# A change to a kernel

A Trainium2 kernel in raw Bass. Each change is traced through the code before it is run; then its result is given, and at the end why.

## The inputs

From the reference program:

~~~python
D_MODEL = 1024
BATCH = 1
SEQ = 512
DEPTH = 1
DEC_BATCH = 8
DEC_SEQ = 4
PAST_LEN = 512
PAGE_SIZE = 128
MIX_WIDTH = D_MODEL
HG_HEADS = 4
HG_DIM = (MIX_WIDTH // 2) // HG_HEADS
HG_WIDTH = HG_HEADS * HG_DIM
HG_CHUNK = 32
MB_HEADS = 8
MB_DIM = (MIX_WIDTH - HG_WIDTH) // MB_HEADS
MB_WIDTH = MB_HEADS * MB_DIM
MB_BLOCK = 256
MB_TOPK = 3
MB_QBLK = 64
IN_WIDTHS = (HG_WIDTH, HG_WIDTH, HG_WIDTH, HG_WIDTH, MB_WIDTH, MB_WIDTH, MB_WIDTH)
IN_PROJ = sum(IN_WIDTHS)
MEM_LEN = 256
XA_HEADS = 4
XA_DIM = D_MODEL // XA_HEADS
N_GROUPS = 4
EXP_PER_GROUP = 8
N_EXPERTS = N_GROUPS * EXP_PER_GROUP
EXP_TOPK = 2
D_EXPERT = D_MODEL
MOE_BLK = 128
RMS_EPS = 1e-6
kernel_name = 'hymba_hgrn2_moba_hmoe_step'
~~~

The reference program's inputs, by name, type and shape:

~~~text
x_prompt: float32 [1, 512, 1024]
x_sample: float32 [8, 4, 1024]
state_hgrn: float32 [1, 8, 4, 128, 128]
cache_moba_k: float32 [1, 40, 128, 8, 64]
cache_moba_v: float32 [1, 40, 128, 8, 64]
cache_mem_k: float32 [1, 8, 256, 4, 256]
cache_mem_v: float32 [1, 8, 256, 4, 256]
page_table: int32 [8, 4]
mem_prompt: float32 [1, 256, 1024]
g_mix: float32 [1, 1024]
w_in: float32 [1, 1024, 3584]
hg_lb: float32 [2, 512]
hg_norm: float32 [1, 128]
w_out: float32 [1, 1024, 1024]
g_cross: float32 [1, 1024]
g_mem: float32 [1, 1024]
w_xq: float32 [1, 1024, 1024]
w_xk: float32 [1, 1024, 1024]
w_xv: float32 [1, 1024, 1024]
w_xo: float32 [1, 1024, 1024]
g_ffn: float32 [1, 1024]
w_grp: float32 [1, 1024, 4]
b_grp: float32 [1, 4]
w_exp: float32 [1, 1024, 32]
b_exp: float32 [1, 32]
w1: float32 [1, 32, 1024, 1024]
w3: float32 [1, 32, 1024, 1024]
w2: float32 [1, 32, 1024, 1024]
g_final: float32 [1024]
~~~

## The kernel

This version passes the check below. Parts that the changes do not touch are left out, as marked.

~~~python
from contextlib import ExitStack
import numpy as np
import concourse.bass as bass
from concourse import mybir
F32 = mybir.dt.float32
U32 = mybir.dt.uint32
I32 = mybir.dt.int32
ACT = mybir.ActivationFunctionType
ALU = mybir.AluOpType
AX = mybir.AxisListType.X
P = 128
D = 1024
KC = D // P
SEQ = 512
NT = SEQ // P
NB, NQ = 8, 4
NS = NB * NQ
TOK = SEQ + NS
TILES = [(i, P) for i in range(NT)] + [(NT, NS)]
# ... lines 20 to 24 left out
PAST = NPG * PAGE
# ... lines 26 to 28 left out
NE = NG * EPG
# ... lines 30 to 34 left out
NEG = -1e30
def constants():
# ... lines 37 to 60 left out
    sb = np.full((P, PAST + 2 * NS), NEG)
    sb[:, :PAST] = -slope[:, None] * (PAST + q[:, None] - np.arange(PAST)[None])
    for g in range(2):
        for k in range(NS):
            ok = (k // NQ == 4 * g + b) & (k % NQ <= q)
            sb[:, PAST + NS * g + k] = np.where(ok, -slope * (q - k % NQ), NEG)
    c["c_sbias"] = sb
# ... lines 68 to 73 left out
OUTS = [("y_prompt", (1, SEQ, D)), ("y_sample", (NB, NQ, D)), ("hg_prompt", (1, 1, HG, HD, HD)),
# ... lines 75 to 79 left out
WBLOCKS = [("w_in", IN[n], n) for n in ("mk", "hf", "hq", "mq", "mv", "hg", "hi")] + \
# ... lines 81 to 83 left out
WPOS = {n: i for i, (_, _, n) in enumerate(WBLOCKS)}
LAST_HALF = [NT] + list(range(NT))
X1_HALF = [0, 1, 2, 3, NT]
CROSS_ORDER = [("XS", 0), ("XS", 1), ("XPT", 0), ("XS", 2), ("XOT", 0), ("XPT", 1), ("XS", 3), ("XOT", 1),
# ... lines 88 to 94 stand in the diff
    jobs = []
    def add(eng, *name):
        jobs.append((name, eng))
    def turned(what, tiles):
        for i, _ in tiles:
            add("A", what, i, 0)
            add("V", what, i, 1)
    def all_of(eng, what, numbers=range(5)):
        for n in numbers:
# ... lines 104 to 107 left out
    for i, _ in TILES:
        turned("hT", TILES[i:i + 1])
# ... lines 110 to 112 left out
    add("A", "hf", "rows")
    all_of("A", "hf")
    add("A", "hq", "rows")
    all_of("V", "hq")
    add("A", "mq", "rows")
# ... lines 118 to 131 left out
    turned("memT", TILES[:MT])
# ... lines 133 to 149 left out
    def keys_turned(what, b, engines="AVAV"):
        for c in range(4):
            add(engines[c], what, b, c)
    keys_turned("KT", 0, "AAAA")
    keys_turned("KT", 1)
    add("A", "o", NT)
# ... lines 156 to 163 stand in the diff
    add("V", "x1", 0, 2)
    keys_turned("KT", 4)
    add("A", "Pt", 0)
    add("V", "Ptn", 0)
    keys_turned("KT", 5)
    add("A", "Os", 0)
    add("V", "x1", 0, 3)
    keys_turned("KT", 6)
    add("V", "OsT", 0)
    keys_turned("KT", 7)
# ... lines 174 to 188 left out
    def first_half(what, samples):
        for i, _ in TILES:
# ... lines 191 to 198 left out
    add("A", "xq", 0, "rows")
    add("V", "xq", 0, 3)
    add("A", "xq", 0, 4)
    add("A", "xq", 1, "rows")
# ... lines 203 to 233 left out
class Banks:
    def __init__(self, nc, psum, sem):
        self.psum = psum
# ... lines 237 to 263 left out
        self.sem, self.n = sem, 0
# ... lines 265 to 270 left out
def step_kernel(nc, a):
    with ExitStack() as ctx:
        def sb(name, shape, dt=F32):
            return ctx.enter_context(nc.sbuf_tensor(name, shape, dt))
        def sem(name):
            return ctx.enter_context(nc.semaphore(name))
        ring = sb("ring", [P, 12, 2, D])
        r_x = sb("r_x", [P, 5 * D])
        r_h = sb("r_h", [P, KC * TOK])
        r_mix = sb("r_mix", [P, KC * TOK])
        r_c = sb("r_c", [P, 16 * TOK])
        spare = sb("spare", [P, 2 * D])
        gain = spare[:, 0:D]
        ident = sb("ident", [P, P])
        maskd = spare[:, D:D + SEQ]
        early = sb("early", [P, 2400])
        masks = sb("masks", [P, NS])
        bsel = sb("bsel", [P, NB])
        gcol = sb("gcol", [P, 2, KC])
        mvs = spare[0:NS, D + SEQ:2 * D]
        srows = sb("srows", [P, P])
        before = sb("before", [P, P])
        ones = sb("ones", [P, P])
        iota = sb("iota", [P, P])
        tokid = sb("tokid", [P, 5])
        steps = sb("steps", [P, 8])
        lbl = sb("lbl", [P, 2, HG])
# ... lines 298 to 306 stand in the diff
        dl = sb("dl", [P, HG, NCH + NB])
        stat = sb("stat", [P, 4, 2 * NT])
        table = sb("table", [P, NBLK // 2], U32)
        atts = sb("atts", [P, HG * NS])
        slot_tok = sb("slot_tok", [P, NBLK])
        slot_gate = sb("slot_gate", [P, NBLK])
        ovi = sb("ovi", [1, 1 + XBLK], I32)
        gates = sb("gates", [P, 2, 5])
        psum_t = ctx.enter_context(nc.psum_tensor("psum", [P, 8, 512], F32))
        psum = [psum_t[:, n, :] for n in range(8)]
        tok_rows = nc.dram_tensor("tok_rows", [TOK, D], F32, kind="Internal").ap()
# ... lines 318 to 332 left out
        xr = part(r_x, 0, 5, D)
        hT = part(r_h, 0, KC, TOK)
        mixT = part(r_mix, 0, KC, TOK)
        hn = [part(r_c, D * n, D) for n in range(2)]
# ... lines 337 to 419 left out
        sel = [part(early, TOK * (1 + u), TOK) for u in range(2)]
# ... lines 421 to 429 left out
        ys = [part(r_c, 3072 + 512 * n, 512) for n in range(2)]
        he = [part(r_c, 8 * TOK + 512 * n, 512) for n in range(2)]
        h2 = [part(r_c, 8 * TOK + 1024 + 512 * n, 512) for n in range(2)]
        late_ys = [part(r_c, 6400 + 512 * u, 512) for u in range(2)]
        late_sel = [part(r_c, 6400 + 1024 + TOK * u, TOK) for u in range(2)]
        yout = [part(r_c, at, D) for at in (0, D, 2 * D, 8 * TOK, 8 * TOK + D)]
        J = Banks(nc, psum, sem)
        x_in = [sem(f"x{i}_in") for i in range(5)]
        gain0_in, gain_in = sem("gain0_in"), sem("gain_in")
        const_in = sem("const_in")
        ident_in = sem("ident_in")
        w_in = [sem(f"wslot{n}_in") for n in range(2)]
# ... lines 442 to 444 left out
        k_in = [sem(f"k{n}_in") for n in range(3)]
        v_in = sem("v_in")
        xk_in = [sem(f"xk{n}_in") for n in range(3)]
        xv_in = sem("xv_in")
        xr_in = [sem(f"xr{n}_in") for n in range(2)]
        rtw_in = sem("router_weights_in")
        rooted = sem("rooted")
        normed = sem("normed")
# ... lines 453 to 459 left out
        qx_done = sem("qx_done")
# ... lines 461 to 463 left out
        xr_new = sem("xr_new")
        first_in = {n: sem(f"moe_first_w{n}_in") for n in (2, 3)}
# ... lines 466 to 470 left out
        sel_made, sum_full, sum_free = sem("selections_made"), sem("sums_full"), sem("sums_free")
        late_sel_made, late_sum_full, late_sum_free = (sem(f"late_{n}") for n in ("selections_made", "sums_full", "sums_free"))
        out_mk, out_mv, out_s, out_memv = (sem(f"out_{n}") for n in ("mk", "mv", "s", "memv"))
        out_memk = [sem(f"out_memk{n}") for n in range(2)]
        out_s0 = [sem(f"out_s0_{n}") for n in range(2)]
# ... lines 476 to 481 stand in the diff
        up_exp, up_free = sem("up_exp"), sem("up_free")
        ht_full, ht_free = sem("ht_full"), sem("ht_free")
        y_free = sem("y_free")
        dve_moe = sem("dve_moe_steps")
        fin_out = sem("fin_out")
# ... lines 487 to 494 left out
        y_rows = a["y_prompt"].rearrange("b (i p) d -> p (b i) d", p=P)
        y_samp = a["y_sample"].rearrange("b t d -> (b t) d")
        def rows(i):
            return P if i < NT else NS
        def tok(i):
            return slice(P * i, P * i + rows(i))
        last = {"hf": ("hf", 4), "hq": ("hq", 4), "mk": ("mk", 4), "mq": ("mq", 4), "mv": ("mv", 4),
                "hi": ("hi", 4), "hg": ("hg", 4)}
        for n in range(2):
            last[f"o{n}"] = ("x1", n, NT)
            last[f"xk{n}"] = ("mem", n, 1)
            last[f"xv{n}"] = ("mem", 2 + n, 1)
            last[f"xq{n}"] = ("xq", n, 4)
            last[f"xo{n}"] = ("x2", n, (NT, LAST_HALF[-1])[n])
        w_moe = [a["w1"][0], a["w3"][0], a["w2"][0]]
        def moe_place(p):
            if p in (2, 3):
                return part((r_h, r_mix)[p - 2], 0, 4, D)
            q = p if p < 2 else p - 2
            return ring[:, 2 * q:2 * q + 2, :, :].rearrange("p a b n -> p (a b) n")
# ... lines 515 to 521 left out
        pairs_of_rows = {2: (part(r_c, 2048, 2, D), part(spare, 0, 2, D)),
                         3: (part(r_c, 8 * TOK, 2, D), part(r_c, 8 * TOK + 2 * D, 2, D))}
        def first_row(r, kk):
            return pairs_of_rows[r][kk // 2][:, kk % 2, :]
        def reused(j, c):
            return not isinstance(j, int) or 2 * j + c >= 2
        def moe_chunk(r, e):
            m, q = (r % 2, r // 2) if r < 4 else (2, r - 4)
            return w_moe[m][e][512 * q:512 * (q + 1), :].rearrange("(p a) n -> p a n", a=4)
        def load_pages(eng, pages, dst, pool_name, b, s):
            for j in range(NPG):
                src = a[pool_name][0][bass.ds(pages[b][j], 1)].rearrange("a r h d -> (a r) (h d)")
                eng.dma_start(dst[:, j, :], src).then_inc(s, 16)
        @block.sync
        def _(sp):
            for i in range(NT):
                sp.dma_start(xr[:, i, :], x_rows[:, i, :]).then_inc(x_in[i], 16)
                if i == 0:
                    sp.dma_start(gain[:, :], a["g_mix"].to_broadcast([P, D])).then_inc(gain0_in, 16)
            sp.dma_start(xr[0:NS, NT, :], x_samp).then_inc(x_in[NT], 16)
            def weights(tag):
                n = WPOS[tag]
                name, col, _ = WBLOCKS[n]
                if n >= 2:
                    J.wait_filled(sp, *last[WBLOCKS[n - 2][2]])
                src = a[name][0].rearrange("(k p) n -> p k n", p=P)[:, :, 512 * col:512 * (col + 1)]
                if tag == "mk":
                    sp.dma_start(wslot[n % 2][:, 0:KC // 2, :], src[:, 0:KC // 2, :]).then_inc(w_first_in, 16)
                    sp.dma_start(wslot[n % 2][:, KC // 2:, :], src[:, KC // 2:, :]).then_inc(w_in[n % 2], 16)
                    return
                sp.dma_start(wslot[n % 2], src).then_inc(w_in[n % 2], 16)
# ... lines 553 to 569 left out
            sp.wait_ge(qx_done, 1)
# ... lines 571 to 579 left out
            J.wait_filled(sp, "KT", 0, 3)
            key_pages(3)
            J.wait_filled(sp, "KT", 1, 3)
# ... lines 583 to 585 left out
            for b in (5, 6, 7):
                J.wait_filled(sp, "KT", b - 3, 3)
# ... lines 588 to 602 left out
            for r in range(2, 6):
                sp.dma_start(moe_place(r + 2), moe_chunk(r, int(r < 4))).then_inc(wm_in[r + 2], 16)
            sp.wait_ge(out_mv, 32)
            sp.wait_ge(out_memv, 16)
            for n in range(2):
                sp.dma_start(pairs_of_rows[2][n], moe_chunk(2, 0)[:, 2 * n:2 * n + 2, :]).then_inc(first_in[2], 16)
            J.wait_filled(sp, "XOsT", 1, 1)
            sp.dma_start(moe_place(3), moe_chunk(1, 1)).then_inc(wm_in[3], 16)
            def slot_of(half):
                J.wait_filled(sp, *last[f"xo{half}"])
                r = WPOS[f"xo{half}"] % 2
                sp.dma_start(moe_place(r), moe_chunk(r, 0)).then_inc(wm_in[r], 16)
            def behind_output(i):
                J.wait_filled(sp, "x2", 1, i)
                sp.dma_start(first_row(3, i), moe_chunk(3, 0)[:, i, :]).then_inc(first_in[3], 16)
# ... lines 618 to 624 left out
            sp.dma_start(moe_place(2), moe_chunk(0, 1)).then_inc(wm_in[2], 16)
            def up_first(b, n):
                for r in range(2):
                    p = up_block(n, r) % 8
                    if n == 2 and isinstance(b, int):
# ... lines 630 to 632 left out
                    sp.dma_start(moe_place(p), moe_chunk(r, b + n)).then_inc(wm_in[p], 16)
            def up_second(b, n):
                for r in range(2, 4):
                    p = up_block(n, r) % 8
                    sp.wait_ge(up_used, 4 * b + (4 * n - 5 + r))
                    sp.dma_start(moe_place(p), moe_chunk(r, b + n)).then_inc(wm_in[p], 16)
            def down_weights(b, n):
                for q in range(2):
# ... lines 641 to 643 left out
                    sp.dma_start(moe_place(p), half).then_inc(wm_in[p], 16)
# ... lines 645 to 651 left out
            down_weights(NE - 4, 1)
            up_first(NE - 4, 3)
            up_second(NE - 4, 3)
            down_weights(NE - 4, 2)
# ... lines 656 to 666 stand in the diff
                            ex = sp.value_load(ovi[0:1, bass.ds(2 * j + (u + 1), 1)], min_val=0, max_val=NE - 1)
# ... lines 668 to 676 stand in the diff
            for n, (buf, name) in enumerate(CONSTS):
                if n == 1:
                    pool.wait_ge(x_in[NT], 16)
                full = buf[:, :] if len(buf.shape) == 2 else buf[:, :, :].rearrange("p a b -> p (a b)")
# ... lines 681 to 685 left out
            pool.wait_ge(normed, 5)
# ... lines 687 to 689 left out
            pool.dma_start(gain[:, :], a["g_mem"].to_broadcast([P, D])).then_inc(gain_in, 16)
# ... lines 691 to 694 left out
            pool.wait_ge(normed, 7)
            pool.dma_start(gain[:, :], a["g_cross"].to_broadcast([P, D])).then_inc(gain_in, 16)
# ... lines 697 to 700 left out
            for n in range(2):
                pool.wait_ge(out_s0[n], 16)
                pool.dma_start(xr[:, 2 * n:2 * n + 2, :], x_rows[:, 2 * n:2 * n + 2, :]).then_inc(xr_in[n], 16)
            pool.wait_ge(out_s, 16)
            pool.dma_start(xr[0:NS, NT, :], x_samp).then_inc(xr_in[1], 16)
# ... lines 706 to 733 left out
            pool.dma_start(gain[:, :], a["g_final"].to_broadcast([P, D])).then_inc(gain_in, 16)
            for c in range(2, NE // 2):
                gather(c)
            pool.wait_ge(ov_routed, 1)
# ... lines 738 to 743 stand in the diff
            st = Steps(a_step)
            def rstd_root(n, src, width, out_junk):
                r = src.shape[0]
                st.did(act.activation(out_junk, src, ACT.Square, accum_out=ss[0:r, n:n + 1]))
                st.settle(act)
                act.activation(y0[0:r, n:n + 1], ss[0:r, n:n + 1], ACT.Abs_reciprocal_sqrt, scale=1.0 / width, bias=EPS)\
                    .then_inc(rooted, 1)
            def norm_root(n, src, junk=None):
                r = src.shape[0]
                rstd_root(n, src, D, hn[n % 2][0:r, :] if junk is None else junk)
            def evac(out, *name, view=None):
                J.wait_filled(act, *name)
                src = J.bank(*name)
                J.empties(act.activation(out, view(src) if view else src, ACT.Copy), *name)
            def sample_rows(*what):
                evac(srows[:, :], *what, "rows", view=lambda s: s[:, 0:P])
            def turned(what, i):
                evac(hT[:, 0:4, tok(i)], what, i, 0,
                     view=lambda s: s.rearrange("p (k t) -> p k t", k=4)[:, :, 0:rows(i)])
            def rows_evac(dst, what, i):
# ... lines 764 to 767 left out
                for n in range(4):
                    ins = act.activation(dst[0:NS, P * n:P * (n + 1)], J.bank(what, i)[NS * n:NS * (n + 1), 0:P], ACT.Copy)
                J.empties(ins, what, i)
            for i, r in TILES:
# ... lines 772 to 774 left out
                norm_root(i, xr[0:r, i, :])
# ... lines 776 to 848 left out
            for i, r in TILES:
                J.wait_filled(act, "hg", i)
                out, src = (gh[:, i, :], J.bank("hg", i)) if i < NT else (ghs, J.bank("hg", i)[:, 0:P])
                act.activation(out, src, ACT.Exp, scale=-1.0).then_inc(exped, 1)
# ... lines 853 to 872 left out
            def head_squares(i):
                J.wait_filled(act, "o", i)
                act.wait_ge(o_gated, i + 1)
                src = J.bank("o", i)
# ... lines 877 to 886 left out
            def probs(p, n):
                act.wait_ge(s_share, 2 * NT * p + n + 1)
                x = pb[n % 2][n // 2]
                act.activation(x, x, ACT.Copy, scale=stat[:, 3, n:n + 1]).then_inc(s_prob, 1)
# ... lines 891 to 933 left out
            act.activation(hy0[:, 0:NT, :], hss[:, 0:NT, :], ACT.Abs_reciprocal_sqrt, scale=1.0 / HD, bias=EPS).then_inc(o_root, 1)
# ... lines 935 to 937 left out
            def keys_turned(b):
                if b >= 2:
                    act.wait_ge(sc_full, b // 2)
                for c in (range(4) if b == 0 else (0, 2)):
                    evac(kT[b % 2][:, c, :], "KT", b, c)
# ... lines 943 to 957 left out
            act.activation(hy0[:, NT, 0:1], hss[:, NT, 0:1], ACT.Abs_reciprocal_sqrt, scale=1.0 / HD, bias=EPS).then_inc(o_root, 1)
# ... lines 959 to 1052 left out
            for n, i in enumerate(LAST_HALF):
                x, y, row = xr[0:rows(i), i, :], slice(12 + n, 13 + n), hn[n % 2][0:rows(i), :]
# ... lines 1055 to 1057 left out
                st.did(act.activation(row, x, ACT.Square, accum_out=ss[0:rows(i), y]))
                turned("h3T", i)
                st.settle(act)
                act.activation(y0[0:rows(i), y], ss[0:rows(i), y], ACT.Abs_reciprocal_sqrt, scale=1.0 / D, bias=EPS)\
                    .then_inc(rooted, 1)
                act.wait_ge(scaled, n + 1)
                st.did(act.activation(row, x, ACT.Copy, scale=nt[0:rows(i), 2, y]))
                st.settle(act)
                act.dma_start(tok_rows[P * i:P * i + rows(i), :], row).then_inc(rows_out[n % 2], 16)
# ... lines 1067 to 1069 left out
            def rows_turned(j):
                act.wait_ge(xt_full, j + 1)
                for k in range(4):
                    ins = act.activation(xT[:, 4 + k, :], psum[1][:, P * k:P * (k + 1)], ACT.Copy, scale=gcol[:, 1, 4 + k:5 + k])
                ins.then_inc(xt_free, 1)
            def gate_exp(j, c):
# ... lines 1076 to 1078 left out
                    act.wait_ge(up_free, 2 * j + (c - 1))
                act.activation(he[u], psum[2 + 2 * u], ACT.Exp, scale=-1.0).then_inc(up_exp, 1)
            def down(j, c, late=False):
                u = c % 2
# ... lines 1083 to 1089 stand in the diff
                gate_exp(j, 1)
                rows_turned(j + 1)
                down(j, 0)
            rows_turned(0)
# ... lines 1094 to 1099 left out
            act.wait_ge(ov_routed, 1)
            n_ov = act.value_load(ovi[0:1, 0:1], min_val=0, max_val=XBLK)
            gate_exp(NE // 2 - 1, 0)
            down(NE // 2 - 1, -1)
# ... lines 1104 to 1109 stand in the diff
                        rows_turned(j)
# ... lines 1111 to 1120 stand in the diff
            act.wait_ge(out_memk[0], 16)
            act.wait_ge(out_memk[1], 16)
            act.wait_ge(out_memv, 16)
            act.wait_ge(out_s0[0], 16)
            act.wait_ge(out_s0[1], 16)
        @block.vector
        def _(dve):
# ... lines 1128 to 1131 left out
            def evac(out, *name, view=None):
                J.wait_filled(dve, *name)
                src = J.bank(*name)
                J.empties(dve.tensor_copy(out, view(src) if view else src), *name)
# ... lines 1136 to 1140 left out
            def norm_scale(n, src, out):
                r = src.shape[0]
                dve.wait_ge(rooted, n + 1)
                y = refined(y0[0:r, n:n + 1], ss[0:r, n:n + 1], D, [nt[0:r, k, n:n + 1] for k in range(3)], 1)
                dve.scalar_tensor_tensor(out=out, in0=src, scalar=y, in1=gain[0:r, :], op0=ALU.mult, op1=ALU.mult)\
                    .then_inc(normed, 1)
            def turned(what, i):
                evac(hT[:, 4:8, tok(i)], what, i, 1,
                     view=lambda s: s.rearrange("p (k t) -> p k t", k=4)[:, :, 0:rows(i)])
            dve.wait_ge(gain0_in, 16)
            for i, r in TILES:
                norm_scale(i, xr[0:r, i, :], hn[i % 2][0:r, :])
# ... lines 1153 to 1182 left out
            def decayed(h):
# ... lines 1184 to 1213 left out
                if h == 3:
                    dve.wait_ge(gain_in, 16)
# ... lines 1216 to 1255 left out
            def sample_queries_apart():
# ... lines 1257 to 1263 left out
                ins.then_inc(qx_done, 1)
# ... lines 1265 to 1313 left out
            def softmax_stats(src, col, sem_max, n=1):
                dve.tensor_reduce(stat[:, 1, col:col + n], src, AX, ALU.max, negate=True).then_inc(sem_max, 1)
            def probs(p, col, sem_exp, count, sem_prob):
                dve.wait_ge(sem_exp, count)
# ... lines 1318 to 1375 left out
            def keys_turned(b):
                if b >= 2:
                    dve.wait_ge(sc_full, b // 2)
                for c in (1, 3):
                    evac(kT[b % 2][:, c, :], "KT", b, c)
            def sample_probs(g):
# ... lines 1382 to 1384 left out
                dve.tensor_tensor(sx[:, 0:PAST], sbias[:, 0:PAST], psum[6], ALU.add).then_inc(sc_free, 1)
# ... lines 1386 to 1405 left out
            def add_rows(tag, half, i):
                J.wait_filled(dve, tag, half, i)
                x = xr[0:rows(i), i, 512 * half:512 * (half + 1)]
# ... lines 1409 to 1415 left out
            def first_half(what, meanwhile):
                for i, _ in TILES:
# ... lines 1418 to 1420 left out
            def cross_norm(n):
                i = X1_HALF[n]
                norm_scale(7 + n, xr[0:rows(i), i, :], hnx[n % 2][0:rows(i), :])
            keys_turned(1)
            gate_applied(NT)
            for n in range(8):
# ... lines 1427 to 1434 stand in the diff
            dve.wait_ge(xr_in[1], 32)
            add_rows("x1", 0, 2)
            keys_turned(4)
            new_probs_turned(0)
            keys_turned(5)
            add_rows("x1", 0, 3)
            keys_turned(6)
            out_turned(0)
            keys_turned(7)
# ... lines 1444 to 1447 left out
            dve.wait_ge(gain_in, 32)
# ... lines 1449 to 1505 left out
            ins.then_inc(qx_done, 1)
# ... lines 1507 to 1625 left out
            dve.tensor_scalar(table[:, 0:NE // 2], psum[6][:, 0:NE // 2], float(NONE), None, ALU.add).then_inc(routed, 1)
# ... lines 1627 to 1695 left out
            def selections(j, out, made):
                for u in range(2):
                    slot = bass.ds(2 * j + u, 1)
                    dve.tensor_scalar(out[u], toks, slot_tok[:, slot], slot_gate[:, slot], ALU.is_equal, ALU.mult).then_inc(made, 1)
            def sample_rows_added(bank):
                for c in range(4):
                    x = xr[0:NS, NT, :].rearrange("p (h c n) -> p h c n", h=2, c=4)[:, :, c, :]
                    ins = dve.tensor_tensor(x, x, psum_t[NS * c:NS * (c + 1), bank:bank + 2, 0:P], ALU.add)
                return ins
            def rows_added(i, bank):
                x = xr[:, i, :]
                return dve.tensor_tensor(x, x, psum_t[:, bank:bank + 2, :].rearrange("p a n -> p (a n)"), ALU.add)
            def sums_added(j, full, free, before):
                for n, (i, bank) in enumerate(PIECES):
                    dve.wait_ge(full, 5 * j - before + (n + 1))
                    (sample_rows_added(bank) if i == NT else rows_added(i, bank)).then_inc(free, 1)
            def rows_turned(j):
                dve.wait_ge(xt_full, j + 1)
                dve.tensor_tensor(xT[:, 0:4, :], psum[0].rearrange("p (k t) -> p k t", k=4),
                                  gcol[:, 1, 0:4].unsqueeze(2).to_broadcast([P, 4, P]), ALU.mult).then_inc(xt_free, 1)
            def gated_product(j, c):
# ... lines 1717 to 1723 left out
                dve.tensor_tensor(he[u], he[u], psum[2 + 2 * u], ALU.mult).then_inc(dve_moe, 1)
# ... lines 1725 to 1727 left out
                dve.tensor_tensor(h2[u], he[u], psum[3 + 2 * u], ALU.mult).then_inc(up_free, 1)
            def pair(j):
                gated_product(j, 0)
                sums_added(j, sum_full, sum_free, 5)
                rows_turned(j + 1)
                gated_product(j, 1)
                selections(j, sel, sel_made)
# ... lines 1735 to 1738 left out
            rows_turned(1)
            gated_product(0, 1)
            selections(0, sel, sel_made)
            with dve.Fori(1, NE // 2 - 1) as j:
# ... lines 1743 to 1752 stand in the diff
                        rows_turned(j)
                        gated_product(j, 0)
# ... lines 1755 to 1771 stand in the diff
                r = rows(i)
                pe.wait_ge(normed, ready)
                src = hn[n % 2] if rows_src is None else rows_src
                for half in range(2):
                    J.wait_free(pe, what, i, half)
                    s = J.bank(what, i, half)
                    for k in range(4):
                        ins = pe.transpose(s[:, P * k:P * k + r], src[0:r, P * (4 * half + k):P * (4 * half + k + 1)],
# ... lines 1780 to 1787 left out
            def quarters(s, i, w, lhs):
                for k in range(KC):
                    for n in range(4):
                        ins = pe.matmul(s[NS * n:NS * (n + 1), 0:P], rows_at(lhs, i)[:, k, :], w[:, k, P * n:P * (n + 1)],
                                        start=(k == 0), stop=(k == KC - 1), skip_group_check=True)
                return ins
            def features_out(what, *key, chunks=range(5), rows_at=0):
                w = weights(what if not key else f"xq{key[0]}")
                for c in chunks:
                    if c == rows_at:
                        J.wait_free(pe, what, *key, "rows")
                        J.fills(quarters(J.bank(what, *key, "rows"), NT, w, hT), what, *key, "rows")
# ... lines 1800 to 1804 left out
                    else:
                        J.wait_emptied(pe, what, *key, "rows")
# ... lines 1807 to 1885 left out
            for h in range(HG):
                ins = pe.matmul(J.bank("kds")[NS * h:NS * (h + 1), 0:P], fk[:, h, SEQ:TOK], ident[:, :], start=True, stop=True,
                                skip_group_check=True)
# ... lines 1889 to 2005 left out
            def keys_turned(b):
                pe.wait_ge(k_in[b % 3], 16 * NPG * (b // 3 + 1))
                for c in range(4):
                    J.wait_free(pe, "KT", b, c)
                    for j in range(NPG):
                        ins = pe.transpose(J.bank("KT", b, c)[:, P * j:P * (j + 1)], kbuf[b % 3][:, j, P * c:P * (c + 1)],
                                           ident[:, :])
                    J.fills(ins, "KT", b, c)
            def scores(b0):
                if b0 == 4:
                    pe.wait_ge(sc_free, 1)
                J.wait_emptied(pe, "KT", b0 + 1, 2)
                J.wait_emptied(pe, "KT", b0 + 1, 3)
                for b in (b0, b0 + 1):
                    for c in range(4):
                        ins = pe.matmul(psum[6][32 * c:32 * c + 32, :], qxm[:, c, b, :], kT[b % 2][:, c, :],
                                        start=(b % 4 == 0), stop=(b % 4 == 3), skip_group_check=True)
                ins.then_inc(sc_full, 1)
            def new_scores(g):
                J.wait_free(pe, "Sn", g)
                for b in range(4 * g, 4 * g + 4):
                    for c in range(4):
                        ins = pe.matmul(J.bank("Sn", g)[32 * c:32 * c + 32, 0:NS], qxm[:, c, b, :], mkT[:, c, SEQ:TOK],
                                        start=(b % 4 == 0), stop=(b % 4 == 3), skip_group_check=True)
# ... lines 2030 to 2039 left out
            def sample_out(g):
# ... lines 2041 to 2046 left out
                ins = pe.matmul(s, ptn[0:NS, :], mvs[0:NS, :], start=True, stop=True, skip_group_check=True)
                for j in range(NPG):
                    for b in range(4):
                        ins = pe.matmul(s[32 * b:32 * b + 32, :], turned[:, j, b], vbuf[b][:, j, :],
                                        start=False, stop=True, skip_group_check=True)
# ... lines 2052 to 2061 left out
                turn("h2T", X1_HALF[n], 7 + n, 8 + n, hnx[n % 2])
            keys_turned(0)
            keys_turned(1)
            sample_heads_out()
# ... lines 2066 to 2078 stand in the diff
            new_scores(0)
            rows_summed(0, 2)
            keys_turned(4)
            probs_turned(0)
            keys_turned(5)
            sample_out(0)
            rows_summed(0, 3)
            keys_turned(6)
            out_turned(0)
            scores(4)
            keys_turned(7)
            scores(6)
# ... lines 2091 to 2106 left out
            def first_half(what, wtag, lhs, meanwhile, samples):
                w = weights(f"{wtag}0")
                for i, _ in TILES:
# ... lines 2110 to 2189 left out
            def mem_out(g):
# ... lines 2191 to 2193 left out
                for half in range(2):
                    J.wait_free(pe, "XOs", g, half)
                    for j in range(MT):
                        for b in range(4):
                            ins = pe.matmul(J.bank("XOs", g, half)[32 * b:32 * b + 32, :], turned[:, j, b],
                                            xvbuf[b][:, j, 512 * half:512 * (half + 1)], start=(j == 0), stop=(j == MT - 1),
                                            skip_group_check=True)
# ... lines 2201 to 2212 left out
            pe.wait_ge(qx_done, 2)
# ... lines 2214 to 2292 left out
            def every_fourth(src, k):
                four = src[:, 4 * P * (k // 4):4 * P * (k // 4 + 1)]
                return four.rearrange("t (p a) -> t a p", a=4)[:, k % 4, :]
            def rows_turned(j):
                pe.wait_ge(xg_in, 16 * j + 16)
                for k in range(KC):
                    ins = pe.transpose(psum[k // 4][:, P * (k % 4):P * (k % 4 + 1)], every_fourth(xg, k), ident[:, :])
                ins.then_inc(xt_full, 1)
            def up(b, at, c, inside={}, late=False):
                j, u = b + at if at else b, c % 2
                if c == 0:
                    pe.wait_ge(xt_free, 2 * j + 2)
                if reused(j, c):
                    pe.wait_ge(up_free, 2 * j + (c - 1))
                for q in range(2):
                    for m in range(2):
                        first = isinstance(j, int) and (j, c, q) == (0, 0, 1)
                        if first:
                            pe.wait_ge(first_in[2 + m], (32, 64)[m])
                        else:
                            r = 2 * q + m
                            if late:
                                place, count = r, 32 * j + (16 * c - 112)
                            elif isinstance(j, int) and (j, c) == (0, 0):
                                place, count = r, 16
                            else:
                                place, count = filled(b, at, 6 * c - 4 + r)
                            pe.wait_ge(wm_in[place], count)
                        for kk in range(4):
                            k = 4 * q + kk
                            for half in range(2):
                                ins = pe.matmul(psum[2 + 2 * u + m][CAP * half:CAP * (half + 1), :],
                                                xT[:, k, CAP * u:CAP * (u + 1)],
                                                (first_row(2 + m, kk) if first else moe_place(place)[:, kk, :])
                                                [:, 512 * half:512 * (half + 1)],
                                                start=(k == 0), stop=(k == KC - 1), skip_group_check=True)
# ... lines 2329 to 2357 stand in the diff
                first = isinstance(j, int) and 2 * j + c == 0
                pe.wait_ge(up_free, 2 * j + (c + 1))
                if not first:
                    pe.wait_ge(ht_free, 2 * j + c)
                for n in range(4):
                    ins = pe.transpose(psum[6][:, P * n:P * (n + 1)], every_fourth(h2[u], n), ident[:, :])
                ins.then_inc(ht_full, 1)
                pe.wait_ge(ht_free, 2 * j + (c + 1))
                if not first:
# ... lines 2367 to 2378 stand in the diff
                                            moe_place(place)[:, kk, 512 * half:512 * (half + 1)],
                                            start=(k == 0), stop=(k == KC - 1), skip_group_check=True)
                    ins.then_inc(down_used, 1)
            def pair(b, at):
                j = b + at if at else b
                up(b, at, 0)
                down(b, at, -1)
                up(b, at, 1, pieces(j))
                pe.wait_ge(sum_free, 5 * j - 1)
                rows_turned(j + 1)
                pe.wait_ge(sum_free, 5 * j)
                down(b, at, 0)
            def slot_tables():
                ohr = rt["ohr"].rearrange("p (k i n) -> p k i n", k=2, i=5)
                for name, ready, at in (("ohb", slots_placed, 0), ("oha", slots_gated, 64)):
                    ohs = rt[name].rearrange("p (k i n) -> p k i n", k=2, i=5)
                    pe.wait_ge(ready, 1)
                    for k in range(2):
                        for i, r in TILES:
                            for half in range(2):
                                ins = pe.matmul(psum[7][CAP * half:CAP * (half + 1), at:at + NBLK], ohr[0:r, k, i, :], ohs[0:r, k, i, :],
                                                start=(k == 0 and i == 0), stop=(k == 1 and i == NT), skip_group_check=True)
                ins.then_inc(slots_tabled, 1)
            rows_turned(0)
            up(-1, 1, 0)
            slot_tables()
            up(-1, 1, 1)
# ... lines 2406 to 2408 left out
            with pe.Fori(1, NE // 2 - 2, 2) as b:
                for at in range(2):
                    pair(b, at)
# ... lines 2412 to 2424 stand in the diff
                        for u in range(2):
                            up(j, 0, u, late=True)
                            down(j, 0, u, late=True)
                        pe.wait_ge(late_sel_made, 2 * j - (NE - 2))
                        pe.wait_ge(y_free, 2 * j + 2)
                        for n, (i, bank) in enumerate(PIECES):
                            if n in DRAINED:
# ... lines 2432 to 2443 stand in the diff
def kernel(**inputs):
    import concourse.bacc as bacc
    from concourse.bass_utils import run_bass_kernel_spmd
    nc = bacc.Bacc("TRN2", target_bir_lowering=False, num_devices=1)
    arrays = {name: np.ascontiguousarray(inputs[name]) for name in INS}
    arrays["g_final"] = arrays["g_final"].reshape(1, D)
# ... lines 2450 to 2456 left out
    return tuple(r.results[0][name] for name, _ in OUTS)
~~~

## The check

Each version is built for the chip and then run in the instruction-level simulator with its race detector on. The run must end, and the outputs must be finite and agree with the reference within bounds. A version can fail by a data race, a semaphore race, a deadlock, NaN or inf, wrong values, a read of memory that it has not written, or a refusal by the build. The simulator fills memory that was never written with NaN and refuses most reads of bytes that still belong to an earlier tile.

## Change 1, to the kernel above

~~~diff
--- before.py
+++ after.py
@@ -88,7 +88,7 @@
                ("XPT", 2), ("XPT", 3), ("XOT", 2), ("XOT", 3)]
 PIECES = [(0, 0), (NT, 6), (1, 6), (2, 0), (3, 6)]
 DRAINED = {2: 2, 4: 3}
-LAST_BANKS = [0, 2, 4, 6, 0]
+LAST_SUMS = [(NT, 0), (0, 2), (1, 4), (2, 6), (3, 0)]
 BANKS = (0, 1, 2, 3, 4, 5, 7)
 RING = len(BANKS)
 def plan_jobs():
@@ -156,8 +156,8 @@
     all_of("A", "hgT", range(NT))
     all_of("V", "Us", range(8))
     add("V", "x1", 0, 0)
+    keys_turned("KT", 2)
     add("V", "x1", 0, 1)
-    keys_turned("KT", 2)
     add("A", "hgT", NT)
     keys_turned("KT", 3)
     add("V", "Sn", 0)
@@ -298,9 +298,9 @@
         lb = sb("lb", [P, HG])
         omlb = sb("omlb", [P, HG])
         ghn = sb("ghn", [P, HD])
-        ss = sb("ss", [P, 22])
-        y0 = sb("y0", [P, 22])
-        nt = sb("nt", [P, 4, 22])
+        ss = sb("ss", [P, 27])
+        y0 = sb("y0", [P, 27])
+        nt = sb("nt", [P, 4, 27])
         hss = sb("hss", [P, 5, HG])
         hy0 = sb("hy0", [P, 5, HG])
         hnt = nt[:, :, 0:5 * HG].rearrange("p k (i h) -> p k i h", h=HG)
@@ -476,6 +476,7 @@
         rows_out = [sem(f"rows{n}_out") for n in range(2)]
         a_step, v_step, p_step = sem("act_step"), sem("dve_step"), sem("pool_step")
         wm_in = [sem(f"moe_place{p}_in") for p in range(8)]
+        wm_last_in = [sem(f"moe_last_rows{kk}_in") for kk in range(4)]
         up_used, down_used = sem("moe_up_weights_used"), sem("moe_down_weights_used")
         xg_in = sem("xg_in")
         xt_full, xt_free = sem("xt_full"), sem("xt_free")
@@ -656,11 +657,21 @@
             for q in range(2):
                 p = down_block(NE - 1, q) % 8
                 sp.wait_ge(down_used, 2 * (NE - 3) + q + 1)
-                sp.dma_start(moe_place(p), moe_chunk(4 + q, NE - 1)).then_inc(wm_in[p], 16)
+                if q == 0:
+                    sp.dma_start(moe_place(p), moe_chunk(4, NE - 1)).then_inc(wm_in[p], 16)
+                    continue
+                for kk in range(4):
+                    sp.dma_start(moe_place(p)[:, kk, :], moe_chunk(5, NE - 1)[:, kk, :]).then_inc(wm_last_in[kk], 16)
+            def rows_stored(first):
+                for n, (i, _) in enumerate(LAST_SUMS):
+                    sp.wait_ge(normed, first + n + 1)
+                    sp.dma_start(y_rows[:, i, :] if i < NT else y_samp, yout[i][0:rows(i), :]).then_inc(fin_out, 16)
+            rows_stored(12)
             sp.wait_ge(ov_routed, 1)
             n_ov = sp.value_load(ovi[0:1, 0:1], min_val=0, max_val=XBLK)
             with sp.If(n_ov > 0):
                 sp.wait_ge(down_used, 2 * NE)
+                sp.wait_ge(fin_out, 80)
                 with sp.Fori(0, XBLK // 2) as j:
                     with sp.If(2 * j < n_ov):
                         for u in range(2):
@@ -668,9 +679,8 @@
                             sp.wait_ge(down_used, 4 * j + (2 * NE + 2 * u))
                             for r in range(6):
                                 sp.dma_start(moe_place(r), moe_chunk(r, ex)).then_inc(wm_in[r], 16)
-            for i, r in TILES:
-                sp.wait_ge(normed, 13 + i)
-                sp.dma_start(y_rows[:, i, :] if i < NT else y_samp, yout[i][0:r, :]).then_inc(fin_out, 16)
+                rows_stored(17)
+                sp.wait_ge(fin_out, 160)
             sp.wait_ge(fin_out, 80)
         @block.gpsimd
         def _(pool):
@@ -738,6 +748,7 @@
             n_ov = pool.value_load(ovi[0:1, 0:1], min_val=0, max_val=XBLK)
             for c in range(NE // 2, NBLK // 2):
                 with pool.If(n_ov > 2 * c - NE):
+                    pool.wait_ge(fin_out, 80)
                     gather(c)
         @block.scalar
         def _(act):
@@ -1083,7 +1094,8 @@
                 act.wait_ge(ht_full, 2 * j + (c + 1))
                 act.activation(heT[u].rearrange("p c t -> p (c t)"), psum[6], ACT.Copy).then_inc(ht_free, 1)
                 act.wait_ge(down_used, 4 * j + 2 * (c + 1))
-                act.activation((late_ys if late else ys)[u], psum[7], ACT.Copy).then_inc(y_free, 1)
+                last = isinstance(j, int) and 2 * j + c == NE - 1
+                act.activation((late_ys if late or last else ys)[u], psum[7], ACT.Copy).then_inc(y_free, 1)
             def pair(j):
                 gate_exp(j, 0)
                 down(j, -1)
@@ -1104,6 +1116,12 @@
             gate_exp(NE // 2 - 1, 1)
             down(NE // 2 - 1, 0)
             down(NE // 2 - 1, 1)
+            def last_roots(first, new):
+                for n, (i, _) in enumerate(LAST_SUMS):
+                    act.wait_ge(xr_new, new(n))
+                    rstd_root(first + n, xr[0:rows(i), i, :], D, yout[i][0:rows(i), :])
+            act.activation(nt[0:1, 3, 20:21], ss[0:1, 0:1], ACT.Abs_reciprocal_sqrt)
+            last_roots(17, lambda n: n + 1)
             with act.If(n_ov > 0):
                 with act.Fori(NE // 2, NBLK // 2) as j:
                     with act.If(2 * j - NE < n_ov):
@@ -1111,10 +1129,7 @@
                         for u in range(2):
                             gate_exp(j, u)
                             down(j, u, late=True)
-            act.activation(nt[0:1, 3, 20:21], ss[0:1, 0:1], ACT.Abs_reciprocal_sqrt)
-            for i, r in TILES:
-                act.wait_ge(xr_new, i + 1)
-                rstd_root(17 + i, xr[0:r, i, :], D, yout[i][0:r, :])
+                last_roots(22, lambda n: 6)
             act.wait_ge(out_mk, 32)
             act.wait_ge(out_mv, 32)
             act.wait_ge(out_s, 16)
@@ -1427,8 +1442,8 @@
                 sample_states(n)
             dve.wait_ge(xr_in[0], 16)
             add_rows("x1", 0, 0)
+            keys_turned(2)
             add_rows("x1", 0, 1)
-            keys_turned(2)
             sample_heads_normed()
             keys_turned(3)
             sample_probs(0)
@@ -1743,10 +1758,25 @@
                 pair(j)
             n_ov = dve.value_load(ovi[0:1, 0:1], min_val=0, max_val=XBLK)
             j = NE // 2 - 1
+            sums_added(j, sum_full, sum_free, 5)
             gated_product(j, 0)
-            sums_added(j, sum_full, sum_free, 5)
             gated_product(j, 1)
-            selections(j, sel, sel_made)
+            selections(j, [sel[0], late_sel[1]], sel_made)
+            dve.wait_ge(gain_in, 48)
+            dve.wait_ge(sum_free, 5 * (NE // 2))
+            def last_sum_added(n):
+                i, bank = LAST_SUMS[n]
+                dve.wait_ge(sum_full, 5 * (NE // 2) + n + 1)
+                (rows_added(i, bank) if i < NT else sample_rows_added(bank)).then_inc(xr_new, 1)
+            def last_scaled(first, n):
+                i = LAST_SUMS[n][0]
+                norm_scale(first + n, xr[0:rows(i), i, :], yout[i][0:rows(i), :])
+            last_sum_added(0)
+            for n in range(5):
+                if n < 4:
+                    last_sum_added(n + 1)
+                dve.wait_ge(xr_new, n + 1)
+                last_scaled(17, n)
             with dve.If(n_ov > 0):
                 with dve.Fori(NE // 2, NBLK // 2) as j:
                     with dve.If(2 * j - NE < n_ov):
@@ -1755,17 +1785,11 @@
                         gated_product(j, 1)
                         selections(j, late_sel, late_sel_made)
                         sums_added(j, late_sum_full, late_sum_free, 5 * (NE // 2))
-            dve.wait_ge(gain_in, 48)
-            dve.wait_ge(sum_free, 5 * (NE // 2 - 1))
-            def last_sum_added(i):
-                dve.wait_ge(sum_full, 5 * (NE // 2 - 1) + i + 1)
-                (rows_added(i, LAST_BANKS[i]) if i < NT else sample_rows_added(LAST_BANKS[i])).then_inc(xr_new, 1)
-            last_sum_added(0)
-            for i, r in TILES:
-                if i < NT:
-                    last_sum_added(i + 1)
-                dve.wait_ge(xr_new, i + 1)
-                norm_scale(17 + i, xr[0:r, i, :], yout[i][0:r, :])
+                        dve.wait_ge(late_sum_free, 5 * j - 5 * (NE // 2 - 1))
+                        dve.tensor_copy(nt[0:1, 3, 21:22], nt[0:1, 3, 20:21])
+                dve.tensor_copy(nt[0:1, 3, 21:22], nt[0:1, 3, 20:21]).then_inc(xr_new, 1)
+                for n in range(5):
+                    last_scaled(22, n)
         @block.tensor
         def _(pe):
             def turn(what, i, n, ready, rows_src=None):
@@ -2066,13 +2090,13 @@
             for i in range(NT):
                 turn_heads(i)
             sample_states(range(8))
-            pe.wait_ge(qx_done, 1)
-            scores(0)
             J.wait_emptied(pe, "OT", NT - 1)
             J.wait_emptied(pe, "hgT", NT - 1)
             rows_summed(0, 0)
+            keys_turned(2)
+            pe.wait_ge(qx_done, 1)
+            scores(0)
             rows_summed(0, 1)
-            keys_turned(2)
             turn_heads(NT)
             keys_turned(3)
             scores(2)
@@ -2329,29 +2353,29 @@
                         ins.then_inc(up_used, 1)
                         if 2 * q + m in inside:
                             inside[2 * q + m]()
-            def sums(i, bank, src, of):
-                for e in range(2):
+            def sums(i, bank, src, of, experts=(0, 1), start=0, stop=1):
+                for e in experts:
                     for half in range(2):
                         rr = slice(CAP * half, CAP * (half + 1))
                         if i < NT:
                             ins = pe.matmul(psum[bank + half], of[e][rr, P * i:P * (i + 1)], src[e][rr, :],
-                                            start=(e == 0), stop=(e == 1), skip_group_check=True)
+                                            start=(e == start), stop=(e == stop), skip_group_check=True)
                             continue
                         for c in range(4):
                             ins = pe.matmul(psum[bank + half][NS * c:NS * (c + 1), 0:P], of[e][rr, SEQ:TOK], src[e][rr, P * c:P * (c + 1)],
-                                            start=(e == 0), stop=(e == 1), skip_group_check=True)
+                                            start=(e == start), stop=(e == stop), skip_group_check=True)
                 return ins
-            def sums_of(j, n):
+            def sums_of(j, n, experts):
                 i, bank = PIECES[n]
                 if n == 0:
                     pe.wait_ge(sel_made, 2 * j)
-                    pe.wait_ge(y_free, 2 * j)
+                    pe.wait_ge(y_free, 2 * j + (len(experts) - 2))
                 if n in DRAINED:
                     pe.wait_ge(sum_free, 5 * j - 5 + DRAINED[n])
-                sums(i, bank, ys, sel).then_inc(sum_full, 1)
-            def pieces(j):
+                sums(i, bank, ys, sel, experts, 0, experts[-1]).then_inc(sum_full, 1)
+            def pieces(j, experts=(0, 1)):
                 def these(*numbers):
-                    return lambda: [sums_of(j, n) for n in numbers]
+                    return lambda: [sums_of(j, n, experts) for n in numbers]
                 return {0: these(0, 1), 1: these(2), 2: these(3, 4)}
             def down(b, at, c, late=False):
                 j, u = b + at if at else b, c % 2
@@ -2367,12 +2391,16 @@
                     pe.wait_ge(y_free, 2 * j + c)
                 for q in range(2):
                     if late:
-                        place, count = 4 + q, 32 * j + (16 * c - 112)
+                        place, count = 4 + q, 32 * j + (16 * c - (112, 128)[q])
                     else:
                         place, count = filled(b, at, (6 * c + 6 if c < 1 else 8) + q)
-                    pe.wait_ge(wm_in[place], count)
+                    last = isinstance(j, int) and (2 * j + c, q) == (NE - 1, 1)
                     for kk in range(4):
                         k = 4 * q + kk
+                        if last:
+                            pe.wait_ge(wm_last_in[kk], 16)
+                        elif kk == 0:
+                            pe.wait_ge(wm_in[place], count)
                         for half in range(2):
                             ins = pe.matmul(psum[7][CAP * half:CAP * (half + 1), :],
                                             heT[u][:, k % 4, CAP * (k // 4):CAP * (k // 4 + 1)],
@@ -2412,13 +2440,27 @@
             j = NE // 2 - 1
             pe.wait_ge(ov_routed, 1)
             n_ov = pe.value_load(ovi[0:1, 0:1], min_val=0, max_val=XBLK)
-            up(j, 0, 0)
+            up(j, 0, 0, pieces(j, (0,)))
+            pe.wait_ge(sum_free, 5 * j)
             down(j, 0, -1)
-            up(j, 0, 1, pieces(j))
-            pe.wait_ge(sum_free, 5 * j)
+            up(j, 0, 1)
             down(j, 0, 0)
             down(j, 0, 1)
+            last_ys, last_sel = [ys[1], ys[0], late_ys[1]], [sel[1], sel[0], late_sel[1]]
+            def last_sums(n, experts):
+                i, bank = LAST_SUMS[n]
+                return sums(i, bank, last_ys, last_sel, experts, 0, 2)
+            pe.wait_ge(sel_made, NE)
+            pe.wait_ge(y_free, NE - 1)
+            last_sums(0, (0, 1))
+            last_sums(1, (0, 1))
+            pe.wait_ge(y_free, NE)
+            for n in range(5):
+                if n == 4:
+                    pe.wait_ge(xr_new, 1)
+                last_sums(n, (2,) if n < 2 else (0, 1, 2)).then_inc(sum_full, 1)
             with pe.If(n_ov > 0):
+                pe.wait_ge(xr_new, 5)
                 with pe.Fori(NE // 2, NBLK // 2) as j:
                     with pe.If(2 * j - NE < n_ov):
                         rows_turned(j)
@@ -2432,12 +2474,6 @@
                                 pe.wait_ge(late_sum_free, 5 * j - 5 * (NE // 2) + DRAINED[n])
                             sums(i, bank, late_ys, late_sel).then_inc(late_sum_full, 1)
                         pe.wait_ge(late_sum_free, 5 * j - 5 * (NE // 2 - 1))
-            pe.wait_ge(sel_made, NE)
-            pe.wait_ge(y_free, NE)
-            for i, _ in TILES:
-                if i == NT:
-                    pe.wait_ge(xr_new, 1)
-                sums(i, LAST_BANKS[i], ys, sel).then_inc(sum_full, 1)
 INS = ["x_prompt", "x_sample", "state_hgrn", "cache_moba_k", "cache_moba_v", "cache_mem_k", "cache_mem_v", "page_table",
        "mem_prompt", "g_mix", "w_in", "hg_lb", "hg_norm", "w_out", "g_cross", "g_mem", "w_xq", "w_xk", "w_xv", "w_xo",
        "g_ffn", "w_grp", "b_grp", "w_exp", "b_exp", "w1", "w3", "w2", "g_final"]
~~~

### Trace

1. The hunks in order.
 - `LAST_BANKS` becomes `LAST_SUMS` = (NT,0),(0,2),(1,4),(2,6),(3,0).
 - Plan: `KT 2` moves ahead of `("V","x1",0,1)`.
 - `ss`, `y0`, `nt` grow from 22 to 27 columns.
 - Four new semaphores `wm_last_in`.
 - Sync: the last down chunk goes as four row DMAs; `rows_stored(12)` precedes the overflow `If`, `rows_stored(17)` is inside it.
 - Pool: overflow gathers wait `fin_out` 80.
 - Scalar: the last expert's rows go to `late_ys[1]`; roots 17..21 come before the `If`, 22..26 inside it.
 - Vector: `KT 2` order; the tail is reordered; the last selection goes to `late_sel[1]`; norms come before and inside the `If`.
 - Tensor: KT/scores order; `sums` takes an expert list; the last down waits per row; the last sums start early; the old final sums go.

2. Plan order. The plan has x1(0,0), KT2, x1(0,1), hgT NT, KT3. Tensor issues `rows_summed(0, 0)`, `keys_turned(2)`, `scores(0)`, `rows_summed(0, 1)`, `turn_heads(NT)`, `keys_turned(3)`. Vector runs add x1 0, `keys_turned(2)`, add x1 1. The three agree. Could KT2 overwrite `kT[0]` before `scores(0)` reads it? Both evacuating engines hold: `if b >= 2: ... wait_ge(sc_full, b // 2)`, so they wait for 1, raised by `scores(0)`. Does `keys_turned(2)` on Tensor need those evacuations first? It writes four banks, each after `J.wait_free`, for older jobs in a ring of seven. KT2's c0..c3 take four consecutive ring places, and for their banks the evacuations of those four are needed only by jobs seven later.

3. The places before KT2 must therefore be emptied without `scores(0)`. Going back seven from KT2 c3 gives KT2 c0..c2, x1(0,0), Us 7, Us 6, Us 5 for the later places, while c3's own predecessor is Us 5 and c0's is Us 2. Vector order before `keys_turned(2)` is `sample_states(n)` for eight, then x1(0,0), so these empty first. Tensor's `kbuf[2]` is filled by `k_in[2]`, independent of `scores(0)`. Scalar reaches `keys_turned(2)`, waits `sc_full` 1, which needs `qx_done` 1 (Vector, far earlier) and KT1 evacuated. No cycle. `scores(2)` needs `KT 3` as before.

4. Columns. `ss`, `y0`, `nt` at 27 cover 22..26. Growth is 5+5+20 fp32 columns, 120 bytes a partition. The dummy root writes `nt[0:1, 3, 20:21]`; `norm_scale` uses `nt[..., k<3]`. No overlap in row 3. The overflow copies read `nt[0:1,3,20:21]`, written by Scalar: is Vector ordered after it? Scalar issues the dummy before `last_roots(17)`, each of which increments `rooted`; Vector waited `rooted` 18..22 before the `If`, and Scalar completes in strict queue order, so the write lies behind. Closed.

5. Last up. `up(j,0,0,pieces(j,(0,)))` with j=15. `sums_of` waits `sel_made` 30, `y_free` 2*15-1 = 29. Previously accumulated pieces used experts 28 and 29 in `ys[0]`, `ys[1]`. Experts finished before `down(j,0,-1)`: up to 28, so y_free 29 is reached. Start=(e==0), stop=(e==experts[-1]=0). The five pieces then add only expert 28. Expert 29 goes to `ys[1]` with `sel[1]`, held until the final sums: `last_ys = [ys[1], ys[0], late_ys[1]]`. Experts 29, 30, 31 thus complete the set.

6. Bank clashes in that up: PIECES use banks 0,1 and 6,7. `up(c=0)` uses banks 2,3. `xT` was already evacuated from 0,1, since `up` first waits `xt_free` 2j+2 = 32. Bank 6 was last read as `ht`, bank 7 as y: piece 1 uses banks 6,7, and `y_free` 29 says bank 7 was read; `ht_free` 29 was waited by `down(28)`. Then `pe.wait_ge(sum_free, 5 * j)` = 75 precedes `down(j,0,-1)`. Counts: pieces run j=1..15, five each, so 75 is the full total. Internal `DRAINED`: 70+2 and 70+3; Vector's `sums_added(15)` frees 71.. in order. Closed.

7. Vector order: `sums_added(j)` now comes ahead of `gated_product(j,0)`. `sums_added` needs `sum_full` 71..75, issued inside up(c=0), whose blocks q=0,m=0 etc. need no gated product of 30. But is y_free 29 dependent on anything of Vector later? Expert 28's down ran in pair(14) after `gated_product(14,0)`. Fine. Scalar: `gate_exp(15,0)` precedes `down(15,-1)`; gate_exp for 30 needs bank 2 done, and through that up Vector's `sums_added`, which now comes first. Fine.

8. Selections. `selections(j,[sel[0], late_sel[1]])` writes `sel[0]` for 30 while `sel[0]` (28) was read by pieces of j=15: Vector waited sum_full 75 in `sums_added`, so that read is done. `sel[1]` (29) stays. `late_sel[1]` lies in `r_c` at 6400+1024+544 = 7968 to 8512 of 8704 (16*544). Its neighbours: `late_ys[1]` 6912..7424. `he` is at 4352..5376, `h2` 5376..6400, `ys` 3072..4096. No clash there. Does `late_ys`' place clash with `pairs_of_rows[3]`, 4352 to 8448? Yes in space: second pair 6400..8448, read by expert 0's up. Those reads finished at j=0, and `yout[3]` = 4352..5376, `yout[4]` = 5376..6400, `yout[0..2]` = 0..3072.

9. Is `yout` in use by anything live? `yout[0..2]` at 0..3072: `heT`, `xT`, `xg` places are in left-out lines. The earlier code wrote `yout` after all blocks; now expert 31's sums still precede the norms. Scalar writes junk squares into `yout[i]` after `xr_new`, so after final sums for that tile, which follow every `down` outside the overflow branch. `h2` (yout 4) is read by down's transposes and `he` (yout 3) by Vector's gated products, already finished. `ys[1]`, `ys[0]` at 3072..4096 do not overlap `yout`. `late_ys`/`late_sel` above 6400 do not either. Prefetched gathers: overflow gathers now wait `fin_out` 80, and `gather(c)` for c=15 is consumed by `rows_turned(15)`. Good.

10. y places. Scalar's `last` writes expert 31 to `late_ys[1]`: 2*15+1 = 31 = NE-1. For expert 30, u=0, `ys[0]` is overwritten; its expert-28 reader must be finished: `down_used` 62+.. is after `sum_free` 75 on Tensor. Closed. In the Fori `j` is not int, and `down(j,0)` uses `j` int 15 outside. Closed.

11. Last sums. Tensor waits `sel_made` 32 and `y_free` 31, then banks 0,1 and 2,3 with (29, 30), no stop. Are banks 2..5 free? Expert 30 used banks 2,3 and 31 used 4,5; `down(30)` waited `up_free` 31, `down(31)` waited `up_free` 32, so Vector has read both. Bank 0,1 piece n=3 was freed by sum_free 75. Then `y_free` 32, expert 31 finishes them; banks 4,5 after. Bank pair 6,7: bank 7 was read at y_free 32, bank 6 by `ht_free`, waited in `down(31)`. n=4 reuses 0,1 after `xr_new` 1. But is `xr_new` 1 the first sum, (NT,0)? Its base: the printed counts previously used `xr_new` i+1 too. Consistent.

12. Accumulation with the sample tile: bank 0 gets four quadrants c with start for e==0, in two halves of the output columns: `start=(e == start)` for both `half` 0 and 1, rr at different rows but different banks `bank+half`. One chain each. Bits cleared per bank and quadrant are hit only by that chain. Quadrant chains stay open between the two calls with no other write to banks 0..3. Good; stop=2 on the last.

13. Vector's tail. `sum_full` base: 75 plus n+1, matches `5 * (NE // 2) + n + 1` only if 80 is the base; NE//2 = 16, giving 80. Earlier the base was `5 * (NE // 2 - 1)` = 75 with pieces of j=1..15. Does 80 arise? Pieces run for j=1..15 only if pair 0 has none: `up(-1,1,1)` takes no pieces. So is the increment total 75 before the last sums? In the old code pieces(j=15) summed experts 28, 29, ending at 5*15 = 75, and the last sums counted from 75. So the base 80 disagrees with 75 and is resolved by counting.

14. Counting `sum_free`: the only increments are `.then_inc(free, 1)` in `sums_added` with that semaphore. Vector calls it in `pair(j)` under `dve.Fori(1, NE // 2 - 1)`, j=1..14, which is 70, and once for j=15, reaching 75. Tensor agrees: at j=1 `pair` waits `5*j` = 5, and at j=15 it waits 75. `last_sum_added` increments `xr_new` only, and the overflow's calls use `late_sum_free`. The new line `dve.wait_ge(sum_free, 5 * (NE // 2))` asks for 80 on the engine that alone raises it. The replaced line asked for `5 * (NE // 2 - 1)` = 75. Likewise `sum_full` reaches 75 + 5 = 80, while `last_sum_added(0)` asks for 81. Could j=0 add five? Then every printed wait, such as 71..75 for the pieces of j=15, would have been satisfied one trip early; the printed lines call no sums for j=0.

15. Effects of that stall: Vector stops before `last_sum_added(0)`, outside any `If`. `xr_new` never reaches 1; Tensor stops at n=4, Scalar in `last_roots(17)`, sync in `rows_stored(12)` at `normed` 13. All wait for ever.

16. Remaining places: the late down place count `(112, 128)[q]` matches place 5 missing one 16; `late_sum_free` waits and `fin_out` 160 in the overflow are reached only after the stall. The per-row DMA semaphores each have one writer and one 16-count.

17. Weighing: the plan order, banks and buffers close; the counts in the Vector tail do not. The wait for 80 on `sum_free`, whose total is 75, is met on every schedule and before any output is stored. The forecast is a hang.

Verdict before the run: it deadlocks (chance of passing: 4 in 100).

### Result

The version deadlocked.

~~~text
DeadlockException: Deadlock detected!
simulate(): machine quiescent with 42 timeline(s) still parked — deadlock:
  core 0 I-2136: parked on SemWait { wait: SyncWait { sync_type: semaphore, id: 152, ant_name: Some("xr_new"), wait_mode: sem_ge_imm, wait_value: Some(1), wait_reg: None }, receive_overhead_ns: 8 }
  core 0 I-3865: parked on SemWait { wait: SyncWait { sync_type: semaphore, id: 170, ant_name: Some("sums_free"), wait_mode: sem_ge_imm, wait_value: Some(80), wait_reg: None }, receive_overhead_ns: 11 }
[cut]
~~~

## Trying a fix

Step 14 found it: the message's `sums_free` 80 is Vector's new wait, though only 75 increments exist; `xr_new` 1 is a wait behind it, on Tensor or Scalar. The twin base in `last_sum_added` asks `sum_full` for 81 to 85 of 80. Both bases need 75.

~~~diff
--- before.py
+++ after.py
@@ -1764,8 +1764,8 @@
             selections(j, [sel[0], late_sel[1]], sel_made)
             dve.wait_ge(gain_in, 48)
-            dve.wait_ge(sum_free, 5 * (NE // 2))
+            dve.wait_ge(sum_free, 5 * (NE // 2 - 1))
             def last_sum_added(n):
                 i, bank = LAST_SUMS[n]
-                dve.wait_ge(sum_full, 5 * (NE // 2) + n + 1)
+                dve.wait_ge(sum_full, 5 * (NE // 2 - 1) + n + 1)
                 (rows_added(i, bank) if i < NT else sample_rows_added(bank)).then_inc(xr_new, 1)
             def last_scaled(first, n):
~~~

Vector then waits for its own 75 `sum_free` increments, and for `sum_full` 76 to 80, which the five last sums of Tensor raise in order. Each wait covers exactly the tile that is added next. The patch takes no space and adds no semaphore. The remaining risk is a second fault in the tail or in the overflow branch, whose left-out place counts were hidden by the stall; the printed counts there agree. Chance of passing: 88 in 100.

The patched version passed the check.

The pass confirms that bases of 75 let the tail run to its end, in the simulator only, since the patched version was not run on a chip. The patch cures the fault and gives up nothing of the change: the early sums, the reordered tail and the per-row waits stay. The `sum_full` base was not tested alone, though its count follows from the printed lines. Whether the overflow branch ran is not shown.

## Why change 1 failed

The rule comes from the code: a wait must not exceed the increments that can reach it, and a wait on the engine that alone raises the count must ask only for what that engine has already issued. Before the change `5 * (NE // 2 - 1)` kept to that, because no pieces are summed for j = 0.

A chip would hang too; the Trainium skill, under "Debugging Trainium Hangs", lists unsatisfiable semaphore waits as a cause. A chip was not run.

The trace in hindsight. Step 14 decided it, and step 15 follows the stall to the other engines.

One figure is loose in step 14: "`sum_full` reaches 75 + 5 = 80". In the failing run it could reach only 79, since Tensor halts before the fifth last sum, as step 15 itself has it; 81 is out of reach either way. Step 17's "before any output is stored" is too wide: sync waits `out_mv` 32 and `out_memv` 16 before the last weights, so by those names other outputs were stored earlier, and what `rows_stored` holds back is the `y_prompt` and `y_sample` rows.

The patched version's pass settles, for the simulator only and outside the overflow branch, the doubts closed in steps 2 to 12: the KT order, the overlaps in `r_c`, the split sums. What steps 4 and 9 say of the overflow copies and gathers it settles only if that branch ran. Steps 9 and 16 rested partly on left-out lines: the places of `xg`, `xT` and `heT`, and `down_block`.

To carry over. When a tail is reordered and its semaphore thresholds are rewritten, recount every increment by loop trips, the skipped first trip included, and compare the total with the new wait. Check too whether the waiting engine is the only one that raises it.
